# A change to a kernel

A Trainium2 kernel in Tile for eight cores. Each change is traced through the code before it is run; then its result is given, and at the end why.

## The inputs

From the reference program:

~~~python
D_MODEL = 1024
BATCH = 1
SEQ = 512
DEPTH = 2
N_MIXERS = 4
N_MEM = 256
EPS = 1e-6
NEG = -1e30
D_FF = ((8 * D_MODEL // 3 + 255) // 256) * 256
POOL_WINDOWS = (2, 4, 8, 16)
POOL_GROUP = D_MODEL // len(POOL_WINDOWS)
NSA_HEADS = 16
NSA_KV_HEADS = 4
NSA_HEAD_DIM = D_MODEL // NSA_HEADS
NSA_CMP_BLOCK = 32
NSA_CMP_STRIDE = 16
NSA_SEL_BLOCK = 64
NSA_N_SELECT = 16
NSA_WINDOW = 512
NSA_CMP_HIDDEN = 4 * NSA_HEAD_DIM
NSA_Q_BLOCK = 64
NSA_KV_WIDTH = NSA_KV_HEADS * NSA_HEAD_DIM
NSA_FORCE = 1e4
NSA_IN_WIDTH = D_MODEL + 6 * NSA_KV_WIDTH + 3 * NSA_HEADS
GLA_HEADS = 4
GLA_DK = D_MODEL // 2 // GLA_HEADS
GLA_DV = D_MODEL // GLA_HEADS
GLA_GATE_RANK = 16
GLA_TAU = 16.0
GLA_CHUNK = 64
GLA_IN_WIDTH = 2 * GLA_HEADS * GLA_DK + 2 * GLA_HEADS * GLA_DV + GLA_GATE_RANK
CONV_WIDTH = 31
XATTN_HEADS = 4
XATTN_HEAD_DIM = D_MODEL // XATTN_HEADS
kernel_name = "hybrid_pool_nsa_gla_conv_macaron"
F32 = jnp.float32
~~~

The reference program's inputs, by name, type and shape, before any split over the cores:

~~~text
x: bfloat16 [1, 512, 1024]
mem: bfloat16 [1, 256, 1024]
ffn1_norm: bfloat16 [2, 1024]
ffn1_w_in: bfloat16 [2, 1024, 5632]
ffn1_w_out: bfloat16 [2, 2816, 1024]
mix_norm: bfloat16 [2, 1024]
xattn_norm: bfloat16 [2, 1024]
mem_norm: bfloat16 [2, 1024]
xattn_w_q: bfloat16 [2, 1024, 1024]
xattn_w_kv: bfloat16 [2, 1024, 2048]
xattn_w_o: bfloat16 [2, 1024, 1024]
ffn2_norm: bfloat16 [2, 1024]
ffn2_w_in: bfloat16 [2, 1024, 5632]
ffn2_w_out: bfloat16 [2, 2816, 1024]
pool_w: bfloat16 [1, 4, 256, 256]
pool_b: bfloat16 [1, 1024]
pool_scale: bfloat16 [1, 1024]
nsa_w_in: bfloat16 [1, 1024, 2608]
nsa_cmp_pos: bfloat16 [1, 2, 32, 64]
nsa_cmp_w1: bfloat16 [1, 2, 2048, 256]
nsa_cmp_w2: bfloat16 [1, 2, 256, 64]
nsa_w_o: bfloat16 [1, 1024, 1024]
gla_w_in: bfloat16 [0, 1024, 3088]
gla_w_gate_up: bfloat16 [0, 16, 512]
gla_b_gate: bfloat16 [0, 512]
gla_norm: bfloat16 [0, 256]
gla_w_o: bfloat16 [0, 1024, 1024]
conv_w_in: bfloat16 [0, 1024, 2048]
conv_b_in: bfloat16 [0, 2048]
conv_dw: bfloat16 [0, 31, 1024]
conv_b_dw: bfloat16 [0, 1024]
conv_ln_g: bfloat16 [0, 1024]
conv_ln_b: bfloat16 [0, 1024]
conv_w_out: bfloat16 [0, 1024, 1024]
conv_b_out: bfloat16 [0, 1024]
final_norm: bfloat16 [1024]
~~~

## The kernel

This version passes the check below. Parts that the changes do not touch are left out, as marked.

~~~python
import numpy as np
import ml_dtypes
import concourse.bass as bass
from concourse import mybir
BF = mybir.dt.bfloat16
H = mybir.dt.float16
F32 = mybir.dt.float32
I32 = mybir.dt.int32
ACTF = mybir.ActivationFunctionType
ALU = mybir.AluOpType
AXX = mybir.AxisListType.X
ALL8 = ("core_a", "core_b", "hbm")
HEAD4 = ("core_a", "core_b")
GROUPS = [list(range(8))]
S = 512
D = 1024
FS = 352
FT = [128, 128, 96]
EPS = 1e-6
NEG = -1e30
T = 128
NCH = S // T
SW = 2
RS_SCALE = 2.0
# ... lines 25 to 41 left out
def _tables():
# ... lines 43 to 56 left out
    ident = np.eye(128, dtype=np.float32)
    causal = np.where(q[None, :] <= q[:, None], 0.0, NEG).astype(np.float32)
    perm = np.zeros((128, 128), np.float32)
    perm[(q + 64) % 128, q] = 1.0
# ... lines 61 to 64 left out
    consts = np.concatenate([ident, causal, perm, cmask.reshape(128, 128), np.ones((128, 128), np.float32)], axis=1)
    vis = (q >= 31).astype(np.float32)[:, None]
    constf = np.concatenate([ident, vis], axis=1)
    bf = ml_dtypes.bfloat16
    return bands.astype(bf), consts.astype(bf), constf.astype(np.float32)
class K:
    def __init__(self, tc, ins, outs):
        self.tc, self.nc, self.ins, self.out = tc, tc.nc, ins, outs[0]
    def run(self):
        tc = self.tc
        with tc.sbuf_pool(name="wp", bufs=1) as wp, \
                tc.sbuf_pool(name="st", bufs=1) as st, \
                tc.sbuf_pool(name="xp", bufs=1) as xp, \
                tc.sbuf_pool(name="tp", bufs=3) as tp, \
# ... lines 79 to 99 stand in the diff
        return self.ps.tile([128, 512 if dtype == F32 else 1024], dtype, name="sm", tag="sm", bufs=2)
    def load(self):
        nc, ins, wp, st = self.nc, self.ins, self.wp, self.st
        pid = nc.sync.partition_id()
        dma = nc.sync.dma_start
        bands, consts, constf = _tables()
        self.xin = st.tile([128, 4, 128], BF, name="xin")
        dma(out=self.xin[:], in_=ins["x"][0].rearrange("(j p) d -> p j d", p=128))
        cst = st.tile([128, 640], BF, name="cst")
        nc.scalar.dma_start(out=cst[:], in_=nc.inline_tensor(consts, name="cst_tab")[:, :])
        vec = st.tile([32, 128], BF, name="vec")
        nc.vector.memset(vec[:], 0.0)
        for i, nm in enumerate(("ffn1_norm", "mix_norm", "xattn_norm", "ffn2_norm")):
            nc.scalar.dma_start(out=vec[2 * i:2 * i + 2, :], in_=ins[nm][:, :])
        nc.scalar.dma_start(out=vec[8:9, :], in_=ins["final_norm"][:].unsqueeze(0))
        nc.scalar.dma_start(out=vec[9:10, :], in_=ins["pool_b"][:, :])
        nc.scalar.dma_start(out=vec[10:11, :], in_=ins["pool_scale"][:, :])
        nc.scalar.dma_start(out=vec[16:32, :], in_=ins["mem_norm"][:, :].rearrange("l (k p) -> (l k) p", p=128))
        cstf = st.tile([128, 129], F32, name="cstf")
        nc.scalar.dma_start(out=cstf[:], in_=nc.inline_tensor(constf, name="cstf_tab")[:, :])
        self.ident, self.causal, self.perm = cst[:, 0:128], cst[:, 128:256], cst[:, 256:384]
        self.cmask = cst[:, 384:512].rearrange("p (i n) -> p i n", i=4)
        self.ones = cst[:, 512:640]
        identh = st.tile([128, 128], H, name="identh")
        nc.vector.tensor_copy(identh[:], self.ident)
        self.identh = identh[:]
        onesh = st.tile([128, 1], H, name="onesh")
        nc.vector.memset(onesh[:], 1.0)
        self.onesh = onesh[:]
        permh = st.tile([128, 128], H, name="permh")
        nc.vector.tensor_copy(permh[:], self.perm)
        self.perm = permh[:]
        self.identf, self.vis = cstf[:, 0:128], cstf[:, 128:129]
        self.w_in, self.w_out = {}, {}
        def ffn_w(layer, which):
            wi = wp.tile([128, 8, 2 * FS], BF, name=f"wi{layer}{which}", tag="wi", bufs=3)
            src = ins[f"ffn{which}_w_in"][layer]
# ... lines 137 to 139 left out
            wo = wp.tile([128, 3, D], BF, name=f"wo{layer}{which}", tag="wo", bufs=3)
            so = ins[f"ffn{which}_w_out"][layer]
            dma(out=wo[:, 0:2, :], in_=so[0:256, :].rearrange("(k p) d -> p k d", p=128))
            dma(out=wo[:96, 2, :], in_=so[256:352, :])
            self.w_in[layer, which], self.w_out[layer, which] = wi, wo
        self.wq, self.wk, self.wv, self.wxo = {}, {}, {}, {}
# ... lines 146 to 153 left out
        def qo_w(layer):
            wq = wp.tile([128, 8, 256], BF, name=f"wq{layer}", tag="wq")
            dma(out=wq[:], in_=ins["xattn_w_q"][layer].rearrange("(k p) f -> p k f", p=128))
            wo = wp.tile([128, D], BF, name=f"wxo{layer}", tag="wxo")
            dma(out=wo[:], in_=ins["xattn_w_o"][layer])
            self.wq[layer], self.wxo[layer] = wq, wo
        ffn_w(0, 1)
        self.mem = st.tile([128, 2, D], BF, name="mem")
        dma(out=self.mem[:], in_=ins["mem"][0].rearrange("(j p) d -> p j d", p=128))
        kv_w(0)
        band = st.tile([128, 296], BF, name="band")
        dma(out=band[:], in_=nc.inline_tensor(bands, name="band_tab")[bass.ds(pid, 1)].rearrange("o p c -> p (o c)"))
        self.band, self.pmask = band[:, 0:288], band[:, 288:296]
        pw = self.tp.tile([128, 8, 128], BF, name="pw", tag="early", bufs=1)
        dma(out=pw[:], in_=ins["pool_w"][0].rearrange("g (k p) d -> p (g k) d", p=128))
        self.pw = st.tile([128, 8, 128], BF, name="pwm")
        nc.gpsimd.tensor_mul(self.pw[:], pw[:], self.pmask.unsqueeze(2).broadcast_to([128, 8, 128]))
# ... lines 171 to 173 left out
        wn = wp.tile([128, 8, 518], BF, name="wn")
# ... lines 175 to 177 left out
        for off, dst in ((1024, 128), (1280, 192), (1536, 256), (2048, 320), (1792, 384), (2304, 448)):
            cols.append((g + off, 64, dst))
        cols.append((pid * 6 + 2560, 6, 512))
# ... lines 181 to 183 left out
        w1 = wp.tile([128, 32, 256], BF, name="w1")
        w2 = wp.tile([128, 2, 2, 64], BF, name="w2")
        pos = st.tile([32, 2, 64], BF, name="pos")
        dma(out=pos[:], in_=ins["nsa_cmp_pos"][0].rearrange("v i d -> i v d"))
        for kv in range(2):
            dma(out=w1[kv * 64:(kv + 1) * 64, :, :], in_=ins["nsa_cmp_w1"][0][kv].rearrange("(i d) c -> d i c", d=64))
            dma(out=w2[:, kv, :, :], in_=ins["nsa_cmp_w2"][0][kv].rearrange("(h p) d -> p h d", p=128))
        self.w1, self.w2, self.pos = w1, w2, pos
        wno = wp.tile([128, D], BF, name="wno")
        dma(out=wno[:], in_=ins["nsa_w_o"][0])
        self.wno = wno
# ... lines 195 to 202 stand in the diff
        for i, nm in enumerate(("ffn1", "mix", "xattn", "ffn2")):
# ... lines 204 to 221 stand in the diff
        with tc.collective(replica_groups=GROUPS, shared_outs=[out], shared_ins=[src] if red else [],
# ... lines 223 to 243 stand in the diff
        nc.vector.tensor_scalar(y0[:].bitcast(I32), a.bitcast(I32), -0.5, float(0x5F3759DF), op0=ALU.mult, op1=ALU.add)
        z0 = tp.tile([128, 1], F32, name="rs_1")
        nc.vector.scalar_tensor_tensor(z0[:], y0[:], a, y0[:], op0=ALU.mult, op1=ALU.mult)
        y1 = tp.tile([128, 1], F32, name="rs_2")
        nc.vector.scalar_tensor_tensor(y1[:], z0[:], -3.0, y0[:], op0=ALU.add, op1=ALU.mult)
        z1 = tp.tile([128, 1], F32, name="rs_3")
        nc.vector.scalar_tensor_tensor(z1[:], y1[:], a, y1[:], op0=ALU.mult, op1=ALU.mult)
        y2 = y if y is not None else tp.tile([128, 1], F32, name="rs_4")[:]
        nc.vector.scalar_tensor_tensor(y2, z1[:], -12.0, y1[:], op0=ALU.add, op1=ALU.mult)
        return y2
    def bcast_rows(self, rs, c, tag):
        nc = self.nc
        p = self.sbank()
        for b, r in enumerate(rs):
            nc.tensor.matmul(p[:, b * 128:(b + 1) * 128], r.broadcast_to([128, 128]), self.identf, start=True, stop=True)
# ... lines 259 to 275 stand in the diff
        n = len(acts)
        for i in range(2):
            p = self.bank()
            for d in range(4):
                mt = 4 * i + d
                for k in range(n):
# ... lines 282 to 303 stand in the diff
            p = self.bank()
            pv = p[:, 0:2 * nj * T].rearrange("p (a t) -> p a t", t=T)
            for half in range(2):
                for j in range(nj):
                    o = half * FS + (j0 + j) * 128
# ... lines 309 to 314 stand in the diff
            nc.scalar.activation(th[:m], gu[:m, 0:nj, :], ACTF.Tanh, scale=0.5)
# ... lines 316 to 343 stand in the diff
        for j in range(2):
            junk = tp.tile([128, D], H, name="mjunk", tag="early", bufs=1)
            nc.scalar.activation(junk[:], self.mem[:, j, :], ACTF.Square, accum_out=ss[:, j:j + 1])
        nc.vector.tensor_scalar(ss[:], ss[:], D * EPS, None, op0=ALU.add)
        mr = st.tile([128, 2], F32, name="mr")
        for j in range(2):
            self.rsqrt(ss[:, j:j + 1], mr[:, j:j + 1])
        self.mR = self.bcast_rows([mr[:, 0:1], mr[:, 1:2]], 0, "mR")
# ... lines 352 to 357 stand in the diff
            for kk in range(4):
                for j in range(2):
                    k = 4 * q + kk
                    nc.tensor.transpose(pv[:, kk, j * 128:(j + 1) * 128], self.mem[:, j, k * 128:(k + 1) * 128], self.ident)
            for kk in range(4):
# ... lines 363 to 373 stand in the diff
        p = self.bank()
        pv = p[:].rearrange("p (a t) -> p a t", a=2)
        for m in range(2):
# ... lines 377 to 383 stand in the diff
            for k in range(8):
                nc.tensor.matmul(pv[:, j, :], memT[:, k, j * 128:(j + 1) * 128], self.wv[layer][:, k, :],
# ... lines 386 to 426 stand in the diff
        nm = tp.tile([128, 1], F32, name="xnm")
        nc.vector.tensor_reduce(nm[:], sc[:, 0:256], axis=AXX, op=ALU.max, negate=True)
        pe = tp.tile([128, 256], F32, name="xpe", bufs=2)
        sm = tp.tile([128, 1], F32, name="xsm")
        nc.scalar.activation(pe[:], sc[:, 0:256], ACTF.Exp, bias=nm[:], accum_out=sm[:])
        rs = tp.tile([128, 1], F32, name="xrs")
# ... lines 433 to 449 stand in the diff
        nc.tensor.transpose(pp[:, 0:32], self.pos[:].rearrange("i v d -> i (v d)"), self.ident[:32, :32])
        posT = st.tile([128, 32], BF, name="posT")
        nc.vector.tensor_copy(posT[:], pp[:, 0:32])
        self.cbias = st.tile([128, 2, 2], F32, name="cbias")
        pb = [self.bank(), self.bank()]
        for ht in range(2):
            for i in range(32):
                for kv in range(2):
                    s = slice(kv * 64, (kv + 1) * 64)
                    nc.tensor.matmul(pb[kv][:, ht:ht + 1], self.w1[s, i, ht * 128:(ht + 1) * 128], posT[s, i:i + 1],
# ... lines 460 to 500 stand in the diff
        nb = n1 - n0
        pb = [self.bank(), self.bank()]
        for ht in range(2):
            for i in range(32):
                for kv in range(2):
                    s = slice(kv * 64, (kv + 1) * 64)
                    t0 = n0 * 16 + i
                    nc.tensor.matmul(pb[kv][:, ht * 16:ht * 16 + nb], self.w1[s, i, ht * 128:(ht + 1) * 128],
                                     self.kcT[s, t0:t0 + 16 * (nb - 1) + 1:16], start=(i == 0), stop=(i == 31))
        z = tp.tile([128, 2, 2, 16], F32, name="cz")
        for kv in range(2):
            nc.vector.tensor_add(z[:, kv, :, 0:nb], pb[kv][:, 0:32].rearrange("p (h n) -> p h n", h=2)[:, :, 0:nb],
                                 self.cbias[:, kv, :].unsqueeze(2).broadcast_to([128, 2, nb]))
        zf = z[:].rearrange("p v h n -> p (v h) n")[:, :, 0:nb]
        t1 = tp.tile([128, 4, 16], F32, name="ct1")
        t1v = t1[:, :, 0:nb]
        nc.vector.tensor_mul(t1v, zf, zf)
        nc.vector.tensor_scalar(t1v, t1v, 0.044715, 1.0, op0=ALU.mult, op1=ALU.add)
        nc.vector.tensor_mul(t1v, t1v, zf)
        t2 = tp.tile([128, 4, 16], F32, name="ct2")
        t2v = t2[:, :, 0:nb]
# ... lines 522 to 527 stand in the diff
        nc.vector.tensor_scalar(self.kcmp[:, n0:n1], p[:64, 0:nb], 0.5, None, op0=ALU.mult)
# ... lines 529 to 545 stand in the diff
            nc.tensor.matmul(scv[:, h, 0:NB], self.ident, self.cmask[:, i, 0:NB], start=True, stop=False)
            nc.tensor.matmul(scv[:, h, 0:NB], q[0:64, qs], self.kcmp[:, 0:NB], start=False, stop=True)
# ... lines 548 to 621 stand in the diff
~~~

## The check

Each version is built for the chip and then run in the instruction-level simulator with its race detector on. The run must end, and the outputs must be finite and agree with the reference within bounds. A version can fail by a data race, a semaphore race, a deadlock, NaN or inf, wrong values, a read of memory that it has not written, or a refusal by the build. The simulator fills memory that was never written with NaN and refuses most reads of bytes that still belong to an earlier tile. Tile gives a tile its slot at its first write; tiles of one tag take their slots in the order in which the code first writes them, while other ready work may be reordered; a deadlock over slots is found when the kernel is built. The race detector takes semaphore waits and drains, with what follows from them, as order. Queue order serves between TensorE's matmuls and transposes, except in the row-tile case below; on another engine it does not order a compute instruction's write after an earlier compute instruction's read, whatever the distance. It also counts as data races, when nothing orders them, two engines on one PSUM bank and 32-partition quadrant, reads included; two matmuls from different row tiles of one tiling mode into one bank and quadrant; and two Pool instructions in which different Q7 cores both read or both write the same 16 partitions, the cores being counted from each operand's start partition. A wait on an engine's compute instruction covers its earlier compute instructions. Most reads of SBUF or PSUM bytes last written under another tensor's name are refused, padding included.

## Change 1, to the kernel above

~~~diff
--- before.py
+++ after.py
@@ -79,21 +79,73 @@
                 tc.psum_pool(name="ps", bufs=1) as ps:
             self.wp, self.st, self.xp, self.tp, self.ps = wp, st, xp, tp, ps
             self.load()
-            self.init_x()
-            for c in range(NCH):
-                self.norm_send(c, self.G["ffn1"][0])
-            self.ffn(0, 1, self.G["mix"][0])
-            self.mem_kv(0)
-            self.pool_mixer(self.G["xattn"][0])
-            self.xattn(0)
-            self.nsa_prep()
-            self.ffn(0, 2, self.G["ffn1"][1])
-            self.ffn(1, 1, self.G["mix"][1])
-            self.mem_kv(1)
-            self.nsa(self.G["xattn"][1])
-            self.xattn(1)
-            self.ffn(1, 2, None)
-            self.finish()
+            eng = mybir.EngineType
+            with tc.manual_schedule(engines={eng.PE, eng.Activation, eng.DVE, eng.Pool}):
+                self.vectors()
+                self.drive([self.chunk(c) for c in range(NCH)], [self.background()])
+    def drive(self, mains, fills):
+        self.flags = set()
+        t = 0.0
+        live = [[0.0, i, g, None] for i, g in enumerate(mains)]
+        fill = [[0.0, i, g, None] for i, g in enumerate(fills)]
+        def step(task, pool):
+            nonlocal t
+            t = max(t, task[0])
+            try:
+                y = next(task[2])
+            except StopIteration:
+                pool.remove(task)
+                return
+            if isinstance(y, str):
+                task[3] = y
+                return
+            t += y[0]
+            task[0] = t + y[1]
+        while live:
+            for k in live + fill:
+                if k[3] in self.flags:
+                    k[3] = None
+            ready = [k for k in live if k[3] is None]
+            best = min(ready, key=lambda k: (k[0], k[1])) if ready else None
+            fbest = min([k for k in fill if k[3] is None], default=None, key=lambda k: k[0])
+            if fbest is not None and (best is None or (best[0] > t + 400 and fbest[0] <= best[0])):
+                step(fbest, fill)
+            else:
+                step(best, live)
+        for k in fill:
+            for _ in k[2]:
+                pass
+    def until(self, flag):
+        if flag not in self.flags:
+            yield flag
+    def chunk(self, c):
+        G = self.G
+        self.init_x(c)
+        yield from self.norm_send(c, G["ffn1"][0])
+        yield from self.ffn(0, 1, c)
+        yield from self.norm_send(c, G["mix"][0])
+        yield from self.pool_mixer(c)
+        yield from self.norm_send(c, G["xattn"][0])
+        yield from self.xattn(0, c)
+        yield from self.norm_send(c, G["ffn2"][0])
+        yield from self.ffn(0, 2, c)
+        yield from self.norm_send(c, G["ffn1"][1])
+        yield from self.ffn(1, 1, c)
+        yield from self.norm_send(c, G["mix"][1])
+        yield from self.nsa(c)
+        yield from self.norm_send(c, G["xattn"][1])
+        yield from self.xattn(1, c)
+        yield from self.norm_send(c, G["ffn2"][1])
+        yield from self.ffn(1, 2, c)
+        yield from self.finish(c)
+    def background(self):
+        self.bg_ready = 12000
+        yield (0, self.bg_ready)
+        yield from self.mem_stats()
+        yield from self.mem_kv(0)
+        yield (0, 15000)
+        yield from self.nsa_prep()
+        yield from self.mem_kv(1)
     def bank(self, dtype=F32):
         return self.ps.tile([128, 512 if dtype == F32 else 1024], dtype, name="mm", tag="mm", bufs=6)
     def sbank(self, dtype=F32):
@@ -195,8 +247,12 @@
         kv_w(1)
         qo_w(1)
         ffn_w(1, 2)
+        self.vec = vec
+        self.kmT, self.vm, self.kmL = {}, {}, {}
+    def vectors(self):
+        nc, st = self.nc, self.st
         pv = self.sbank(BF)
-        nc.tensor.transpose(pv[:, 0:32], vec[:], self.ident[:32, :32])
+        nc.tensor.transpose(pv[:, 0:32], self.vec[:], self.ident[:32, :32])
         cols = st.tile([128, 32], F32, name="cols")
         nc.vector.tensor_copy(cols[:], pv[:, 0:32])
         self.G = {}
@@ -204,18 +260,22 @@
             self.G[nm] = [cols[:, 2 * i:2 * i + 1], cols[:, 2 * i + 1:2 * i + 2]]
         self.G["final"] = [None, cols[:, 8:9]]
         self.pool_b, self.pool_scale = cols[:, 9:10], cols[:, 10:11]
+        for nm in ("qT", "qS", "kcT", "kT"):
+            setattr(self, nm, st.tile([128, S], H, name=nm))
+        self.vn = st.tile([128, 4, 128], H, name="vn")
+        self.gate = st.tile([128, 4, 6], F32, name="gate")
+        self.hid = st.tile([128, 2, 2, 32], H, name="hid")
+        self.kcmp = st.tile([64, 32], H, name="kcmp")
+        self.z = [st.tile([128, 128], H, name=f"z{j}") for j in range(4)]
+        self.vcmp = {}
+        self.x = [st.tile([128, T], F32, name=f"x{c}") for c in range(NCH)]
+        self.recv = [None] * NCH
         self.memg = [cols[:, 16 + 8 * l:24 + 8 * l] for l in range(2)]
-    def init_x(self):
-        nc, st = self.nc, self.st
-        self.x = []
+    def init_x(self, c):
+        nc = self.nc
         px = self.sbank(BF)
-        for j in range(4):
-            nc.tensor.transpose(px[:, j * 128:(j + 1) * 128], self.xin[:, j, :], self.ident)
-        for c in range(NCH):
-            x = st.tile([128, T], F32, name=f"x{c}")
-            nc.vector.tensor_copy(x[:], px[:, c * T:(c + 1) * T])
-            self.x.append(x)
-        self.recv = [None] * NCH
+        nc.tensor.transpose(px[:, 0:T], self.xin[:, c, :], self.ident)
+        nc.vector.tensor_copy(self.x[c][:], px[:, 0:T])
     def exchange(self, out, src, c, **kw):
         tc = self.tc
         red = "reduce" in kw
@@ -223,21 +283,26 @@
                            sems=1, stream=f"c{c}") as cc:
             inc = cc.remote_dma_broadcast_einops(out, src, remote_sem=cc.sems[0], **kw)
             cc.wait_inc(cc.sems[0], inc, acquire=[out], acquire_for_writing=[src] if red else [])
-    def stats(self, c, out):
-        nc, tp = self.nc, self.tp
-        sq = tp.tile([128, T], H, name="sq")
-        nc.scalar.activation(sq[:], self.x[c][:], ACTF.Square)
+    def square(self, c):
+        sq = self.tp.tile([128, T], H, name="sq")
+        self.nc.scalar.activation(sq[:], self.x[c][:], ACTF.Square)
+        return sq
+    def stats(self, sq, out):
+        nc = self.nc
         p = self.sbank()
         nc.tensor.matmul(p[:, 0:1], sq[:], self.onesh, start=True, stop=True)
         nc.vector.tensor_scalar(out, p[:, 0:1], D * EPS / 8, None, op0=ALU.add)
     def norm_send(self, c, g):
         nc, xp = self.nc, self.xp
         pay = xp.tile([128, T + SW], H, name=f"pay{c}")
-        self.stats(c, pay[:, T:T + SW].bitcast(F32))
+        sq = self.square(c)
         nc.vector.tensor_scalar(pay[:, 0:T], self.x[c][:], g, None, op0=ALU.mult)
+        yield (0, 900)
+        self.stats(sq, pay[:, T:T + SW].bitcast(F32))
         recv = xp.tile([128, 8, T + SW], H, name=f"recv{c}", bufs=2)
         self.exchange(recv[:].bitcast(F32), pay[:].bitcast(F32), c, repeat="R p f -> S p R f")
         self.recv[c] = recv
+        yield (40, 2400)
     def rsqrt(self, a, y=None):
         nc, tp = self.nc, self.tp
         y0 = tp.tile([128, 1], F32, name="rs_0")
@@ -259,17 +324,11 @@
         R = self.xp.tile([128, len(rs) * 128], F32, name=f"{tag}{c}")
         nc.scalar.activation(R[:], p[:, 0:len(rs) * 128], ACTF.Copy, scale=RS_SCALE)
         return R
-    def rstd(self, c, bcast=True):
+    def rstd(self, c):
         nc, tp = self.nc, self.tp
         ss = tp.tile([128, 1], F32, name="ss")
         nc.vector.tensor_reduce(ss[:], self.recv[c][:, :, T:T + SW].bitcast(F32).rearrange("p r b -> p b r"), axis=AXX, op=ALU.add)
-        r = self.rsqrt(ss[:])
-        return r, (self.bcast_rows([r], c, "R") if bcast else None)
-    def reduce_scatter(self, pay, c, alpha, dtype=H):
-        nc = self.nc
-        y = self.xp.tile([128, T], dtype, name=f"y{c}_{dtype}")
-        self.exchange(y[:], pay[:].rearrange("p a b -> p (a b)"), c, reduce="R p (S f) -> S p f", op=ALU.add)
-        nc.vector.scalar_tensor_tensor(self.x[c][:], y[:], alpha, self.x[c][:], op0=ALU.mult, op1=ALU.add)
+        return self.rsqrt(ss[:])
     def out_proj(self, c, w, acts, alpha, dtype=H):
         nc = self.nc
         pay = self.xp.tile([128, 8, T], dtype, name=f"rs{c}_{dtype}", tag=f"rs{c}")
@@ -282,22 +341,20 @@
                     nc.tensor.matmul(p[:, d * T:(d + 1) * T], w[k][:, mt * 128:(mt + 1) * 128], acts[k],
                                      start=(k == 0), stop=(k == n - 1))
             self.evac(i, pay[:, 4 * i:4 * i + 4, :].rearrange("p a b -> p (a b)"), p[:])
-        self.reduce_scatter(pay, c, alpha, dtype)
+        y = self.xp.tile([128, T], dtype, name=f"y{c}_{dtype}")
+        self.exchange(y[:], pay[:].rearrange("p a b -> p (a b)"), c, reduce="R p (S f) -> S p f", op=ALU.add)
+        yield (8 * n * 66, 5000 if dtype == F32 else 3700)
+        nc.vector.scalar_tensor_tensor(self.x[c][:], y[:], alpha, self.x[c][:], op0=ALU.mult, op1=ALU.add)
     def evac(self, i, out, in_):
         if i % 2:
             self.nc.vector.tensor_copy(out, in_)
         else:
             self.nc.scalar.copy(out, in_)
-    def ffn(self, layer, which, nxt):
-        for c in range(NCH):
-            self.ffn_chunk(layer, which, c)
-            if nxt is not None:
-                self.norm_send(c, nxt)
-    def ffn_chunk(self, layer, which, c):
+    def ffn(self, layer, which, c):
         nc, tp = self.nc, self.tp
         wi, wo = self.w_in[layer, which], self.w_out[layer, which]
         recv = self.recv[c]
-        _, R = self.rstd(c)
+        r = self.rstd(c)
         hT = self.xp.tile([128, 3, T], H, name=f"hT{c}")
         for j0, nj in ((0, 2), (2, 1)):
             m = FT[j0]
@@ -309,6 +366,8 @@
                     for k in range(8):
                         nc.tensor.matmul(pv[:m, half * nj + j, :], wi[:, k, o:o + m], recv[:, k, 0:T],
                                          start=(k == 0), stop=(k == 7))
+            if j0 == 0:
+                R = self.bcast_rows([r], c, "R")
             gu = tp.tile([128, 2 * nj, T], F32, name=f"gu{nj}", bufs=2)
             nc.vector.tensor_mul(gu[:m], pv[:m], R[:m].unsqueeze(1).broadcast_to([m, 2 * nj, T]))
             th = tp.tile([128, nj, T], F32, name=f"th{nj}", bufs=2)
@@ -316,28 +375,30 @@
             sg = tp.tile([128, nj, T], F32, name=f"sg{nj}", bufs=2)
             nc.vector.scalar_tensor_tensor(sg[:m], th[:m], 1.0, gu[:m, 0:nj, :], op0=ALU.add, op1=ALU.mult)
             nc.vector.scalar_tensor_tensor(hT[:m, j0:j0 + nj, :], sg[:m], 0.0625, gu[:m, nj:2 * nj, :], op0=ALU.mult, op1=ALU.mult)
-        self.out_proj(c, [wo[:m, k, :] for k, m in enumerate(FT)], [hT[:m, k, :] for k, m in enumerate(FT)], 4.0,
+            yield (2350, 0) if j0 == 0 else (1050, 1600)
+        yield from self.out_proj(c, [wo[:m, k, :] for k, m in enumerate(FT)], [hT[:m, k, :] for k, m in enumerate(FT)], 4.0,
                       F32 if (layer, which) == (0, 1) else H)
-    def pool_mixer(self, g):
-        nc, tp, st = self.nc, self.tp, self.st
-        z = [st.tile([128, 128], H, name=f"z{j}") for j in range(4)]
-        for j in range(NCH):
-            recv = self.recv[j]
-            r, _ = self.rstd(j, bcast=False)
-            p = self.bank()
-            for k in range(8):
-                nc.tensor.matmul(p[:, 0:128], recv[:, k, 0:T], self.pw[:, k, :], start=(k == 0), stop=(k == 7))
-            nc.vector.tensor_scalar(z[j][:], p[:, 0:128], r, RS_SCALE, op0=ALU.mult, op1=ALU.mult)
-            p2 = self.bank()
-            o = 0 if j == 0 else 144
-            nc.tensor.matmul(p2[:, 0:128], z[j][:], self.band[:, o:o + 128], start=True, stop=(j == 0))
-            if j:
-                o = 0 if j == 1 else 144
-                nc.tensor.matmul(p2[:, 0:16], z[j - 1][:], self.band[:, o + 128:o + 144], start=False, stop=True)
-            y = tp.tile([128, T], F32, name="py", bufs=2)
-            nc.vector.tensor_scalar(y[:], p2[:, 0:T], self.pool_b, self.pool_scale, op0=ALU.add, op1=ALU.mult)
-            nc.vector.tensor_add(self.x[j][:], self.x[j][:], y[:])
-            self.norm_send(j, g)
+    def pool_mixer(self, j):
+        nc, tp, z = self.nc, self.tp, self.z
+        recv = self.recv[j]
+        r = self.rstd(j)
+        p = self.bank()
+        for k in range(8):
+            nc.tensor.matmul(p[:, 0:128], recv[:, k, 0:T], self.pw[:, k, :], start=(k == 0), stop=(k == 7))
+        nc.vector.tensor_scalar(z[j][:], p[:, 0:128], r, RS_SCALE, op0=ALU.mult, op1=ALU.mult)
+        self.flags.add(f"z{j}")
+        yield (530, 1400)
+        if j:
+            yield from self.until(f"z{j - 1}")
+        p2 = self.bank()
+        o = 0 if j == 0 else 144
+        nc.tensor.matmul(p2[:, 0:128], z[j][:], self.band[:, o:o + 128], start=True, stop=(j == 0))
+        if j:
+            o = 0 if j == 1 else 144
+            nc.tensor.matmul(p2[:, 0:16], z[j - 1][:], self.band[:, o + 128:o + 144], start=False, stop=True)
+        y = tp.tile([128, T], F32, name="py")
+        nc.vector.tensor_scalar(y[:], p2[:, 0:T], self.pool_b, self.pool_scale, op0=ALU.add, op1=ALU.mult)
+        nc.vector.tensor_add(self.x[j][:], self.x[j][:], y[:])
     def mem_stats(self):
         nc, st, tp = self.nc, self.st, self.tp
         ss = st.tile([128, 2], F32, name="mss")
@@ -352,6 +413,7 @@
         self.mr = st.tile([128, 2], F32, name="mr2")
         nc.vector.tensor_scalar(self.mr[:], mr[:], RS_SCALE, None, op0=ALU.mult)
         self.memT = [st.tile([128, 8, 256], H, name=f"memT{l}") for l in range(2)]
+        yield (100, 1500)
         for q in range(2):
             p = self.bank(BF)
             pv = p[:].rearrange("p (k t) -> p k t", k=4)
@@ -363,11 +425,9 @@
                 k = 4 * q + kk
                 nc.vector.tensor_scalar(self.memT[0][:, k, :], pv[:, kk, :], self.memg[0][:, k:k + 1], None, op0=ALU.mult)
                 nc.scalar.activation(self.memT[1][:, k, :], pv[:, kk, :], ACTF.Copy, scale=self.memg[1][:, k:k + 1])
-        self.kmT, self.vm, self.kmL = {}, {}, {}
+            yield (530, 1500)
     def mem_kv(self, layer):
         nc, st = self.nc, self.st
-        if layer == 0:
-            self.mem_stats()
         memT = self.memT[layer]
         kmT = st.tile([128, 2, 256], H, name=f"kmT{layer}")
         vm = st.tile([128, 2, 128], H, name=f"vm{layer}")
@@ -377,7 +437,8 @@
             for k in range(8):
                 nc.tensor.matmul(pv[:, m, :], self.wk[layer][:, k, m * 128:(m + 1) * 128], memT[:, k, :],
                                  start=(k == 0), stop=(k == 7))
-        self.split(kmT, pv, 1.0, self.mR[:].unsqueeze(1).broadcast_to([128, 2, 256]), layer, self.st, f"kmL{layer}")
+            yield (1050, 0)
+        self.kmL[layer] = self.split(kmT, pv, 1.0, self.mR[:].unsqueeze(1).broadcast_to([128, 2, 256]), layer, self.st, f"kmL{layer}")
         p = self.bank()
         pv = p[:, 0:256].rearrange("p (a t) -> p a t", a=2)
         for j in range(2):
@@ -386,41 +447,41 @@
                                  start=(k == 0), stop=(k == 7))
             nc.scalar.activation(vm[:, j, :], pv[:, j, :], ACTF.Copy, scale=self.mr[:, j:j + 1])
         self.kmT[layer], self.vm[layer] = kmT, vm
-        self.kmL[layer] = self.low
+        self.flags.add(f"kv{layer}")
+        yield (1050, 0)
     def split(self, hi, src, scale, row, layer, pool, name):
         nc = self.nc
         n = row.shape[2]
         if layer:
             for m in range(2):
                 nc.vector.scalar_tensor_tensor(hi[:, m, :], src[:, m, :], scale, row[:, m, :], op0=ALU.mult, op1=ALU.mult)
-            self.low = None
-            return
+            return None
         full = self.tp.tile([128, 2, n], F32, name=f"xfull{n}", bufs=1)
         for m in range(2):
             nc.vector.scalar_tensor_tensor(full[:, m, :], src[:, m, :], scale, row[:, m, :], op0=ALU.mult, op1=ALU.mult)
         nc.scalar.copy(hi[:], full[:])
-        self.low = pool.tile([128, 2, n], H, name=name)
-        nc.vector.tensor_sub(self.low[:], full[:], hi[:])
-    def xattn(self, layer):
-        for c in range(NCH):
-            self.xattn_chunk(layer, c)
-            self.norm_send(c, self.G["ffn2"][layer])
-    def xattn_chunk(self, layer, c):
+        low = pool.tile([128, 2, n], H, name=name)
+        nc.vector.tensor_sub(low[:], full[:], hi[:])
+        return low
+    def xattn(self, layer, c):
         nc, tp, xp = self.nc, self.tp, self.xp
         recv = self.recv[c]
-        _, R = self.rstd(c)
+        r = self.rstd(c)
         wq = self.wq[layer]
         pq = self.bank()
         pqv = pq[:, 0:256].rearrange("p (a t) -> p a t", a=2)
         for m in range(2):
             for k in range(8):
                 nc.tensor.matmul(pqv[:, m, :], wq[:, k, m * 128:(m + 1) * 128], recv[:, k, 0:T], start=(k == 0), stop=(k == 7))
+        R = self.bcast_rows([r], c, "R")
         qT = tp.tile([128, 2, T], H, name="xq")
-        self.split(qT, pqv, 0.0625, R[:].unsqueeze(1).broadcast_to([128, 2, T]), layer, tp, "xql")
+        low = self.split(qT, pqv, 0.0625, R[:].unsqueeze(1).broadcast_to([128, 2, T]), layer, tp, "xql")
+        yield (1300, 2000)
+        yield from self.until(f"kv{layer}")
         sc = self.bank()
         pairs = [(qT, self.kmT[layer])]
         if layer == 0:
-            pairs += [(self.low, self.kmT[layer]), (qT, self.kmL[layer])]
+            pairs += [(low, self.kmT[layer]), (qT, self.kmL[layer])]
         for i, (q, k) in enumerate(pairs):
             for m in range(2):
                 nc.tensor.matmul(sc[:, 0:256], q[:, m, :], k[:, m, :], start=(i + m == 0), stop=(i == len(pairs) - 1 and m == 1))
@@ -433,17 +494,20 @@
         nc.vector.reciprocal(rs[:], sm[:])
         pn = tp.tile([128, 256], H, name="xpn")
         nc.vector.tensor_scalar(pn[:], pe[:], rs[:], None, op0=ALU.mult)
+        yield (262 * len(pairs), 2000)
         pt = self.bank(H)
         for j in range(2):
             nc.tensor.transpose(pt[:, j * 128:(j + 1) * 128], pn[:, j * 128:(j + 1) * 128], self.identh)
         pT = tp.tile([128, 256], H, name="xpT")
         nc.vector.tensor_copy(pT[:], pt[:, 0:256])
+        yield (130, 700)
         po = self.bank()
         for j in range(2):
             nc.tensor.matmul(po[:, 0:T], self.vm[layer][:, j, :], pT[:, j * 128:(j + 1) * 128], start=(j == 0), stop=(j == 1))
         oT = tp.tile([128, T], H, name="xoT")
         nc.scalar.copy(oT[:], po[:, 0:T])
-        self.out_proj(c, [self.wxo[layer]], [oT[:]], 1.0)
+        yield (130, 700)
+        yield from self.out_proj(c, [self.wxo[layer]], [oT[:]], 1.0)
     def nsa_prep(self):
         nc, st = self.nc, self.st
         pp = self.sbank(BF)
@@ -460,41 +524,37 @@
                                      start=(i == 0), stop=(i == 31))
         for kv in range(2):
             nc.vector.tensor_copy(self.cbias[:, kv, :], pb[kv][:, 0:2])
-        self.qT = st.tile([128, S], H, name="qT")
-        self.qS = st.tile([128, S], H, name="qS")
-        self.kcT = st.tile([128, S], H, name="kcT")
-        self.kT = st.tile([128, S], H, name="kT")
-        self.vn = st.tile([128, 4, 128], H, name="vn")
-        self.gate = st.tile([128, 4, 6], F32, name="gate")
-        self.hid = st.tile([128, 2, 2, 32], H, name="hid")
-        self.kcmp = st.tile([64, 32], H, name="kcmp")
-    def nsa(self, g):
-        for c in range(NCH):
-            self.nsa_proj(c)
-            if c % 2:
-                self.nsa_compress(c // 2)
-                for i in (c - 1, c):
-                    self.nsa_attend(i)
-                    self.norm_send(i, g)
+        yield (1600, 0)
+    def nsa(self, c):
+        yield from self.nsa_proj(c)
+        if c % 2:
+            for i in range(c + 1):
+                yield from self.until(f"n{i}")
+            yield from self.nsa_compress(c // 2)
+        yield from self.nsa_attend(c)
     def nsa_proj(self, c):
         nc, tp = self.nc, self.tp
         recv, wn = self.recv[c], self.wn
-        r, R = self.rstd(c)
+        r = self.rstd(c)
         cs = slice(c * T, (c + 1) * T)
         p = self.bank()
         for b, o in enumerate((0, 128, 256)):
             for k in range(8):
                 nc.tensor.matmul(p[:, b * T:(b + 1) * T], wn[:, k, o:o + 128], recv[:, k, 0:T], start=(k == 0), stop=(k == 7))
+        R = self.bcast_rows([r], c, "R")
         for b, (dst, scale) in enumerate(((self.qT, 0.125), (self.kcT, 1.0), (self.kT, 1.0))):
             nc.vector.scalar_tensor_tensor(dst[:, cs], p[:, b * T:(b + 1) * T], scale, R[:], op0=ALU.mult, op1=ALU.mult)
-        p = self.bank()
-        nc.tensor.matmul(p[:, 0:T], self.perm, self.qT[:, cs], start=True, stop=True)
-        nc.scalar.copy(self.qS[:, cs], p[:, 0:T])
+        yield (1850, 0)
         p = self.bank()
         for k in range(8):
             nc.tensor.matmul(p[:, 0:134], recv[:, k, 0:T], wn[:, k, 384:518], start=(k == 0), stop=(k == 7))
         nc.vector.tensor_scalar(self.vn[:, c, :], p[:, 0:128], r, RS_SCALE, op0=ALU.mult, op1=ALU.mult)
         nc.scalar.activation(self.gate[:, c, :], p[:, 128:134], ACTF.Tanh, scale=r)
+        p = self.bank()
+        nc.tensor.matmul(p[:, 0:T], self.perm, self.qT[:, cs], start=True, stop=True)
+        nc.scalar.copy(self.qS[:, cs], p[:, 0:T])
+        self.flags.add(f"n{c}")
+        yield (650, 800)
     def nsa_compress(self, c):
         nc, tp = self.nc, self.tp
         n0, n1 = ((0, 15), (15, 31))[c]
@@ -522,6 +582,7 @@
         nc.scalar.activation(t2v, t1v, ACTF.Tanh, scale=0.7978845608028654)
         nc.vector.scalar_tensor_tensor(self.hid[:].rearrange("p v h n -> p (v h) n")[:, :, n0:n1], t2v, 1.0, zf,
                                        op0=ALU.add, op1=ALU.mult)
+        yield (3200, 2500)
         p = self.bank()
         for ht in range(2):
             nc.tensor.matmul(p[:64, 0:nb], self.w2[:, 0, ht, :], self.hid[:, 0, ht, n0:n1], start=(ht == 0), stop=(ht == 1))
@@ -529,17 +590,67 @@
         p = self.bank()
         for ht in range(2):
             nc.tensor.matmul(p[:n1, 0:64], self.hid[:, 1, ht, 0:n1], self.w2[:, 1, ht, :], start=(ht == 0), stop=(ht == 1))
-        vc = tp.tile([32, 64], H, name="vcmp")
+        vc = self.st.tile([32, 64], H, name=f"vcmp{c}")
         nc.vector.tensor_scalar(vc[:n1, :], p[:n1, 0:64], 0.5, None, op0=ALU.mult)
-        self.vcmp = vc
+        self.vcmp[c] = vc
+        self.flags.add(f"c{c}")
+        yield (150, 500)
     def nsa_attend(self, i):
-        nc, tp, xp = self.nc, self.tp, self.xp
+        nc, tp = self.nc, self.tp
         N = (i + 1) * 128
         NB = 8 * i + 7
         qs = slice(i * 128, (i + 1) * 128)
-        sums = tp.tile([128, 6], F32, name="nsum")
-        o = self.sbank()
-        ov = o[:, 0:384].rearrange("p (h j d) -> p h j d", h=2, j=3)
+        acc = tp.tile([128, 2, 64], F32, name="noa", bufs=4)
+        oc = tp.tile([128, 2, 64], H, name="noc")
+        for j in range(i + 1):
+            yield from self.until(f"n{j}")
+        def coef(sums, h, j):
+            rs = tp.tile([128, 1], F32, name="nrs")
+            nc.vector.reciprocal(rs[:], sums)
+            cf = tp.tile([128, 1], F32, name="ncf", bufs=8)
+            nc.vector.scalar_tensor_tensor(cf[:], self.gate[:, i, 3 * h + j:3 * h + j + 1], 1.0, rs[:], op0=ALU.add, op1=ALU.mult)
+            return cf
+        for pair in range(2):
+            units = ((0, 0), (1, 1)) if pair == 0 else ((1, 0), (0, 1))
+            q = self.qT if pair == 0 else self.qS
+            pes, cfs = [], []
+            for h, j in units:
+                rows = slice(64 * j, 64 * j + 64)
+                s = self.bank()
+                if i:
+                    nc.tensor.matmul(s[:, 0:i * 128], q[rows, qs], self.kT[rows, 0:i * 128], start=True, stop=True)
+                nc.tensor.matmul(s[:, i * 128:N], self.ident, self.causal, start=True, stop=False)
+                nc.tensor.matmul(s[:, i * 128:N], q[rows, qs], self.kT[rows, i * 128:N], start=False, stop=True)
+                nm = tp.tile([128, 1], F32, name="snm", bufs=4)
+                nc.vector.tensor_reduce(nm[:], s[:, 0:N], axis=AXX, op=ALU.max, negate=True)
+                pe = tp.tile([128, 512], H, name="spe", bufs=5)
+                sm = tp.tile([128, 1], F32, name="ssm", bufs=6)
+                nc.scalar.activation(pe[:, 0:N], s[:, 0:N], ACTF.Exp, bias=nm[:], accum_out=sm[:])
+                pes.append(pe)
+                cfs.append(sm)
+            yield (2 * (66 * (i + 2)), 1200 + 260 * (i + 1))
+            pTs = []
+            for u, (h, j) in enumerate(units):
+                pt = self.bank(H)
+                for kt in range(i + 1):
+                    nc.tensor.transpose(pt[:, kt * 128:(kt + 1) * 128], pes[u][:, kt * 128:(kt + 1) * 128], self.identh)
+                pT = tp.tile([128, 512], H, name="spT", bufs=4)
+                self.evac(u, pT[:, 0:N], pt[:, 0:N])
+                pTs.append(pT)
+                cfs[u] = coef(cfs[u][:], h, 1 + j)
+            yield (2 * 66 * (i + 1), 500 + 130 * (i + 1))
+            for u, (h, j) in enumerate(units):
+                o = self.bank()
+                for kt in range(i + 1):
+                    nc.tensor.matmul(o[:, 0:64], pTs[u][:, kt * 128:(kt + 1) * 128], self.vn[:, kt, 64 * j:64 * j + 64],
+                                     start=(kt == 0), stop=(kt == i))
+                if pair == 0:
+                    nc.vector.tensor_scalar(acc[:, h, :], o[:, 0:64], cfs[u][:], None, op0=ALU.mult)
+                else:
+                    nc.vector.scalar_tensor_tensor(acc[:, h, :], o[:, 0:64], cfs[u][:], acc[:, h, :], op0=ALU.mult, op1=ALU.add)
+        yield (2 * 40 * (i + 1), 0)
+        yield from self.until(f"c{i // 2}")
+        vcmp = self.vcmp[i // 2]
         sc = self.bank()
         scv = sc[:, 0:64].rearrange("p (h n) -> p h n", h=2)
         for h, q in enumerate((self.qT, self.qS)):
@@ -548,74 +659,52 @@
         nm = tp.tile([128, 2], F32, name="cnm")
         nc.vector.tensor_reduce(nm[:], scv[:, :, 0:NB], axis=AXX, op=ALU.max, negate=True)
         pc = tp.tile([128, 2, 32], H, name="cpc")
+        sums = tp.tile([128, 2], F32, name="csm")
         for h in range(2):
-            nc.scalar.activation(pc[:, h, 0:NB], scv[:, h, 0:NB], ACTF.Exp, bias=nm[:, h:h + 1],
-                                 accum_out=sums[:, 3 * h:3 * h + 1])
+            nc.scalar.activation(pc[:, h, 0:NB], scv[:, h, 0:NB], ACTF.Exp, bias=nm[:, h:h + 1], accum_out=sums[:, h:h + 1])
+        yield (130, 1200)
         pt = self.bank(H)
         for h in range(2):
             nc.tensor.transpose(pt[:NB, h * 128:(h + 1) * 128], pc[:, h, 0:NB], self.identh)
         pcT = tp.tile([32, 2, 128], H, name="cpT")
         nc.vector.tensor_copy(pcT[:NB], pt[:NB, 0:256].rearrange("p (h q) -> p h q", h=2))
+        cfs = []
         for h in range(2):
-            nc.tensor.matmul(ov[:, h, 0, :], pcT[:NB, h, :], self.vcmp[:NB, :], start=True, stop=True)
-        for br, hs in ((0, (0, 1)), (1, (1, 0))):
-            for h in hs:
-                j = h if br == 0 else 1 - h
-                rows = slice(64 * j, 64 * j + 64)
-                q = self.qT if j == h else self.qS
-                s = self.bank()
-                if i:
-                    nc.tensor.matmul(s[:, 0:i * 128], q[rows, qs], self.kT[rows, 0:i * 128], start=True, stop=True)
-                nc.tensor.matmul(s[:, i * 128:N], self.ident, self.causal, start=True, stop=False)
-                nc.tensor.matmul(s[:, i * 128:N], q[rows, qs], self.kT[rows, i * 128:N], start=False, stop=True)
-                nm = tp.tile([128, 1], F32, name="snm")
-                nc.vector.tensor_reduce(nm[:], s[:, 0:N], axis=AXX, op=ALU.max, negate=True)
-                pe = tp.tile([128, 512], H, name="spe")
-                nc.scalar.activation(pe[:, 0:N], s[:, 0:N], ACTF.Exp, bias=nm[:],
-                                     accum_out=sums[:, 3 * h + 1 + j:3 * h + 2 + j])
-                pt = self.bank(H)
-                for kt in range(i + 1):
-                    nc.tensor.transpose(pt[:, kt * 128:(kt + 1) * 128], pe[:, kt * 128:(kt + 1) * 128], self.identh)
-                pT = tp.tile([128, 512], H, name="spT")
-                self.evac(br, pT[:, 0:N], pt[:, 0:N])
-                for kt in range(i + 1):
-                    nc.tensor.matmul(ov[:, h, 1 + j, :], pT[:, kt * 128:(kt + 1) * 128], self.vn[:, kt, 64 * j:64 * j + 64],
-                                     start=(kt == 0), stop=(kt == i))
-        rs = tp.tile([128, 6], F32, name="nrs")
-        nc.vector.reciprocal(rs[:], sums[:])
-        cf = tp.tile([128, 6], F32, name="ncf")
-        nc.vector.scalar_tensor_tensor(cf[:], self.gate[:, i, :], 1.0, rs[:], op0=ALU.add, op1=ALU.mult)
-        if i == 0:
-            for h in range(2):
-                nc.vector.tensor_mul(cf[:, 3 * h:3 * h + 1], cf[:, 3 * h:3 * h + 1], self.vis)
-        oc = tp.tile([128, 2, 64], H, name="noc")
+            cf = coef(sums[:, h:h + 1], h, 0)
+            if i == 0:
+                nc.vector.tensor_mul(cf[:], cf[:], self.vis)
+            cfs.append(cf)
+        yield (130, 900)
+        o = self.bank()
         for h in range(2):
-            a = tp.tile([128, 64], F32, name="noa")
-            nc.vector.tensor_scalar(a[:], ov[:, h, 0, :], cf[:, 3 * h:3 * h + 1], None, op0=ALU.mult)
-            b = tp.tile([128, 64], F32, name="nob")
-            nc.vector.scalar_tensor_tensor(b[:], ov[:, h, 1, :], cf[:, 3 * h + 1:3 * h + 2], a[:], op0=ALU.mult, op1=ALU.add)
-            nc.vector.scalar_tensor_tensor(oc[:, h, :], ov[:, h, 2, :], cf[:, 3 * h + 2:3 * h + 3], b[:], op0=ALU.mult, op1=ALU.add)
+            nc.tensor.matmul(o[:, h * 64:(h + 1) * 64], pcT[:NB, h, :], vcmp[:NB, :], start=True, stop=True)
+        for h in range(2):
+            nc.vector.scalar_tensor_tensor(oc[:, h, :], o[:, h * 64:(h + 1) * 64], cfs[h][:], acc[:, h, :], op0=ALU.mult, op1=ALU.add)
+        yield (80, 700)
         pt = self.bank(H)
         nc.tensor.transpose(pt[:, 0:128], oc[:].rearrange("p h d -> p (h d)"), self.identh)
         oT = tp.tile([128, T], H, name="noT")
         nc.vector.tensor_copy(oT[:], pt[:, 0:128])
-        self.out_proj(i, [self.wno], [oT[:]], 0.5)
-    def finish(self):
+        yield (66, 500)
+        yield from self.out_proj(i, [self.wno], [oT[:]], 0.5)
+    def finish(self, c):
         nc, tp, xp = self.nc, self.tp, self.xp
-        for c in range(NCH):
-            pay = xp.tile([128, T + SW], H, name=f"pay{c}")
-            self.stats(c, pay[:, T:T + SW].bitcast(F32))
-            xg = tp.tile([128, T], H, name="fxg")
-            nc.vector.tensor_scalar(xg[:], self.x[c][:], self.G["final"][1], None, op0=ALU.mult)
-            pt = self.bank(H)
-            nc.tensor.transpose(pt[:, 0:T], xg[:], self.identh)
-            nc.scalar.copy(pay[:, 0:T], pt[:, 0:T])
-            recv = xp.tile([128, 8, T + SW], H, name=f"recv{c}", bufs=2)
-            self.exchange(recv[:].bitcast(F32), pay[:].bitcast(F32), c, repeat="R p f -> S p R f")
-            self.recv[c] = recv
-            r, _ = self.rstd(c, bcast=False)
-            ot = xp.tile([128, D], BF, name=f"ot{c}", tag=f"rs{c}")
-            nc.vector.tensor_scalar(ot[:].rearrange("p (r d) -> p r d", r=8), recv[:, :, 0:T], r, RS_SCALE, op0=ALU.mult, op1=ALU.mult)
-            nc.sync.dma_start(out=self.out[0, c * T:(c + 1) * T, :], in_=ot[:])
+        pay = xp.tile([128, T + SW], H, name=f"pay{c}")
+        sq = self.square(c)
+        xg = tp.tile([128, T], H, name="fxg")
+        nc.vector.tensor_scalar(xg[:], self.x[c][:], self.G["final"][1], None, op0=ALU.mult)
+        yield (0, 800)
+        self.stats(sq, pay[:, T:T + SW].bitcast(F32))
+        pt = self.bank(H)
+        nc.tensor.transpose(pt[:, 0:T], xg[:], self.identh)
+        nc.vector.tensor_copy(pay[:, 0:T], pt[:, 0:T])
+        recv = xp.tile([128, 8, T + SW], H, name=f"recv{c}", bufs=2)
+        self.exchange(recv[:].bitcast(F32), pay[:].bitcast(F32), c, repeat="R p f -> S p R f")
+        self.recv[c] = recv
+        yield (100, 2800)
+        r = self.rstd(c)
+        ot = xp.tile([128, D], BF, name=f"ot{c}", tag=f"rs{c}")
+        nc.vector.tensor_scalar(ot[:].rearrange("p (r d) -> p r d", r=8), recv[:, :, 0:T], r, RS_SCALE, op0=ALU.mult, op1=ALU.mult)
+        nc.sync.dma_start(out=self.out[0, c * T:(c + 1) * T, :], in_=ot[:])
 def kernel(tc, ins, outs):
     K(tc, ins, outs).run()
~~~

### Trace

1. The diff in order.
 - `run`: phase loops become four chunk generators and one background generator, emitted by `drive` inside `tc.manual_schedule` for PE, Activation, DVE and Pool.
 - `load`/`vectors`: the vec transpose moves; `qT`, `qS`, `kcT`, `kT`, `vn`, `gate`, `hid`, `kcmp`, `z*`, `x*` become early `st` tiles.
 - `init_x`: one transpose per chunk.
 - `square`, `stats`, `norm_send`: `sq` lives across a yield.
 - `rstd`, `ffn`, `xattn`, `nsa_proj`: `bcast_rows` comes after the matmuls.
 - `out_proj`: takes in the reduce; the x update follows a yield.
 - `pool_mixer`, `mem_stats`, `mem_kv`, `split`: yields, flags `z`, `kv`; `low` becomes local.
 - `nsa`: flags `n`, `c`; `vcmp` in `st`; attend in pairs, with `noa` 4, `ncf` 8, `spe` 5, `ssm` 6, `spT` 4, `snm` 4 buffers.
 - `finish`: per chunk, evacuation on DVE.

2. Start of `drive`. All keys are 0, so chunks 0 to 3 each run `init_x` and `square`, then yield `(0, 900)`. Four `sq` tiles are written on a tag with three slots. Does the fourth hang? ACT's sq3 waits for PE's stats0, which reads sq0. On PE, stats0 follows only the vec transpose and the four `px` transposes. The sm tag's two slots there are freed by DVE copies of the vec transpose and of `px`, none of which needs sq3. The background's first step yields `(0, 12000)` and emits nothing. ACT stalls and then proceeds; no cycle.

3. `xattn(0)` holds `xq` and `xql` (three slots) while `until("kv0")` can block. If all four chunks wrote `xq` before `kmT`, ACT's copy of the fourth would wait on `sc` of chunk 0, which would need `kmT` from a later ACT copy: a cycle. The virtual clock settles it.
 - ffn(0,1) first steps end at 5690, 8040, 10390, 12740; second steps at 13790 to 16940; `out_proj` at 18524, 20108, 21692, 23276.
 - The next chunk key after square of chunk 0 is 24424, more than 400 ahead, so the background takes its first `mem_stats` step (t 23624). Further gaps take the two q steps by about 28162, and m=0 and m=1 of `mem_kv(0)` by about 33272.
 - Chunk 0's first xattn step runs near 33272 to 34572, chunk 1's near 34622. After that the best key is 36572 against t about 35962, so the last `mem_kv(0)` step is emitted, with only two `xq` written.
 The cycle does not form.

4. `mem_kv` keeps bank `pv` across two yields. PE's second `m` matmuls must be reachable: one of six mm slots is held, and every other bank is evacuated by instructions of its own step. Slots come from a free pool, so five keep circulating.

5. `nsa_proj` keeps `r` (tag `rs_4`, three slots) across `yield (1850, 0)`. A fourth DVE write of `rs_4` would hang if three chunks held theirs, as the reader is a later DVE instruction. Other uses of `rs_4` end inside their own step. A chunk that yields at key t resumes before any task with a later key, so all four would have to become ready within the first chunk's 1850. Each chunk's `out_proj` of ffn(1,1) costs 1584, so likely only the second comes before the first resumes. It closes on these costs, though the full clock to this point is not worked out.

6. Attend slots.
 - `noa`: one per chunk, four slots. `ncf`: at most two live per chunk, eight slots.
 - `spe`, five slots: an ACT exp may wait for PE transposes of an earlier chunk; those need only a free bank, and the blocked exps hold few.
 - `ssm`: the wait falls on `reciprocal` for u=0, which has no DVE evacuation of its own step before it.
 - `spT`, four slots: the fifth writer waits for `o` matmuls of the first chunk. Two blocked chunks hold four `pt` banks and `o` needs two: six, which just fits.
 - `oc` takes its slot only at its write near the end.

7. Data flow in nsa. Compress(0) reads `kcT` columns up to 0+31+224=255, covered by n0, n1. Compress(1) reads from 240 to 511, and the loop waits for n0 to n3. `hid[:, 1, ht, 0:n1]` with n1=31 also needs columns 0:15 from compress(0), and no flag names that. Chunk 1 enters compress 800 after n1; chunk 3 needs its own n3 and 800 more. Chunk 1 precedes chunk 3 through the equal pipeline, so compress(0) is traced first. `kcmp` 0:15 is read by chunk 3 only after c1, a further 3200+2500 later.

8. `cbias` has no flag either. `nsa_prep` is a background step ready 15000 after the first gap behind kv0, near 57000, while the chunks still have ffn(0,2) and ffn(1,1), with exchange gaps above 400. It runs first.

9. `vcmp[:NB]`: NB is 7, 15, 23, 31 against n1 of 15, 15, 31, 31, so every row read is written. Units `((1,0),(0,1))` with `qS` match the old br=1; gate index `3*h + 1 + j` matches the old column; `vis` still masks i=0, j=0.

10. PSUM. Rows 0:64 and 64:128 of a pair write two different `s` banks. `o[:, h*64:...]` holds two single start/stop matmuls in sequence; by the Trainium skill's PSUM page `first_mm` clears bits and not data, so the first result stays. DVE then ACT on one `s` bank is ordered through `nm`; the DVE and ACT reads of the vn/gate bank are one tensor, which Tile serializes.

11. Weights. `wq` has one slot; layer 1's load waits for all xattn(0) chunks. Chunk 0 reaches xattn(1) only after c0, far later than chunk 3's xattn(0). `kv_w(1)` needs only `mem_kv(0)`. Space grows by roughly 4 to 5 KiB; the total cannot be formed, as pool lines are left out.

12. Exchanges of chunk c stay on stream `c{c}` in the same emission on every core, and `recv` keeps two slots per chunk. `finish` writes `pay` entirely from DVE, whose fp16 read of PSUM is legal.

13. Forecast: the riskiest accesses are the slots held across yields and the unflagged `hid` and `cbias`. They close on the deterministic order in `drive`, with `best = min(ready, ...)` as the deciding line. What remains open is a slot cycle at some later point of the schedule, then space. A pass is expected.

Verdict before the run: it passes the check (chance of passing: 74 in 100).

### Result

The version was refused by the build.

~~~text
ValueError: Not enough space for pool "tp" with 47.0625 kb per partition, max_allocated=0 in MemoryType.SB. There was 44.5 kb per partition left
Pool allocated at kernel.py:78
~~~

## Trying a fix

The build finds no room for pool "tp": 47.0625 kb asked, 44.5 kb left, so 2.5625 kb, or 2624 bytes, too much. Step 11 named space as open, saying that the total cannot be formed. For this pool it can: the printed tiles, rounded up to 32 bytes and multiplied by their buffers, give exactly 48192 bytes. Among them spe takes 5120, spT 4096, noa 2048, py 1536 and the gu, th and sg tags 12288. The change's larger buffer counts set the overrun off: spe five, spT four, noa four. Those slots are held across yields, so cutting them risks a slot cycle. The repair should shrink tags whose readers all stand in the writer's own step. gu1 beside gu2 costs 2048 bytes, th1 beside th2 costs 1024; one tag for each pair returns 3072.

~~~diff
--- before.py
+++ after.py
@@ -369,7 +369,7 @@
             if j0 == 0:
                 R = self.bcast_rows([r], c, "R")
-            gu = tp.tile([128, 2 * nj, T], F32, name=f"gu{nj}", bufs=2)
+            gu = tp.tile([128, 2 * nj, T], F32, name=f"gu{nj}", tag="gu", bufs=2)
             nc.vector.tensor_mul(gu[:m], pv[:m], R[:m].unsqueeze(1).broadcast_to([m, 2 * nj, T]))
-            th = tp.tile([128, nj, T], F32, name=f"th{nj}", bufs=2)
+            th = tp.tile([128, nj, T], F32, name=f"th{nj}", tag="th", bufs=2)
             nc.scalar.activation(th[:m], gu[:m, 0:nj, :], ACTF.Tanh, scale=0.5)
             sg = tp.tile([128, nj, T], F32, name=f"sg{nj}", bufs=2)
~~~

The pool falls to 45120 bytes, 44.0625 kb, below 44.5. Each shared slot's last reader is emitted before its next writer: hT and sg run on DVE ahead of the next gu write, and the next Tanh needs that gu, so neither tag can form a new cycle. What remains is what the space error hid: a slot cycle over spe, ssm, spT or the mm banks between chunks, which the build finds only after space. Chance of passing: 75 in 100.

The patched version passed the check.

The pass confirms that the shortage was the fault and that no slot cycle lay behind it; the patched version was not run on a chip. The patch cures the fault and keeps every held slot that the change added. It gives up the separate slots of `gu1` and `th1`. `sg1` and `sg2` could share a tag likewise, for another 1024 bytes. Neither shared tag was tested alone, and neither frees enough by itself.

## Why change 1 failed

The rule, which the message states, is that a pool must fit what the earlier ones leave. In that size each tag costs its slots times its widest tile, padded to 32 bytes. The version before had 1.6875 kb spare, by subtraction. Besides the deeper tags, `noa` doubled in width (+1280 in all) and `py` lost its `bufs=2` (+512), while `nob` and `vcmp` left `tp` (−768 and −384). The net is 4096 B in `tp`, and `vcmp0` and `vcmp1` take 256 B more of `st`.

On a chip. The build refuses this version, so no program exists and nothing reaches a chip.

The trace in hindsight. Step 11 went wrong: "Space grows by roughly 4 to 5 KiB; the total cannot be formed, as pool lines are left out". The growth was about right, but it was set against no limit.

The weight, state and exchange tiles are printed too, apart from `wk` and `wv`, whose shapes follow from `self.wk[layer][:, k, m * 128:(m + 1) * 128]` and `self.wv[layer][:, k, :]`. With one slot each for `wk` and `wv`, they come to about 163.3 KiB of the roughly 208 KiB that the Trainium skill's SBUF page gives as usable. That leaves about 44.7, close to what the build reports and below what `tp` needs.

Step 6 read `spe`, `noa`, `ncf`, `ssm` and `spT` only for slot cycles, never for bytes, and no step noticed that `py` lost its `bufs=2`. The patched version keeps those five counts and passes, so no cycle forms over them in this schedule. That does not show that step 6's count of six mm slots, which "just fits", is ever reached; it was asserted rather than traced. Step 13 ranked space behind a slot cycle and expected a pass, although space was the one item for which no total had been formed.

To carry over. When a change raises or drops a `bufs`, widens tiles or adds tags in any pool of a nearly full SBUF, sum every tag as slots times padded bytes for each pool and compare with usable SBUF before studying slot order.
